# A change to a kernel

A Trainium2 kernel in raw Bass. Each change is traced through the code before it is run; then its result is given, and at the end why.

## The inputs

From the reference program:

~~~python
D_MODEL = 1024
BATCH = 1
SEQ = 1024
DEPTH = 2
DEC_BATCH = 8
DEC_SEQ = 8
PAST_LEN = 1024
PAGE_SIZE = 128
N_A_LAYERS = DEPTH // 2
N_B_LAYERS = DEPTH - N_A_LAYERS
N_HEADS = 16
HEAD_DIM = D_MODEL // N_HEADS
CONV_WIDTH = 3
D_FF = -(-8 * D_MODEL // (3 * 256)) * 256
PLE_DIM = 256
Q_BLOCK = 128
EPS = 1e-6
FORGET_BIAS_INIT = 3.0
kernel_name = "yoco_shortconv_forgetting_attn_step"
_drawn_inputs = setup_inputs
def setup_inputs(seed: int = 0) -> dict:
    key = jax.random.key(seed)
    ks = jax.random.split(key, 28)
    n_pages = PAST_LEN // PAGE_SIZE
    n_used = DEC_BATCH * n_pages
    n_pool = n_used + n_used // 4
    def nrm(k, shape, scale):
        return jax.random.normal(k, shape, jnp.float32) * scale
    return {
        'x_prompt': nrm(ks[0], (BATCH, SEQ, D_MODEL), 1.0),
        'x_sample': nrm(ks[1], (DEC_BATCH, DEC_SEQ, D_MODEL), 1.0),
        'state_conv': nrm(ks[2], (N_A_LAYERS, DEC_BATCH, CONV_WIDTH - 1, D_MODEL), 1.0),
        'cache_k': nrm(ks[3], (n_pool, PAGE_SIZE, N_HEADS, HEAD_DIM), 1.0),
        'cache_v': nrm(ks[4], (n_pool, PAGE_SIZE, N_HEADS, HEAD_DIM), 1.0),
        'cache_logf': jax.nn.log_sigmoid(FORGET_BIAS_INIT + nrm(ks[5], (n_pool, PAGE_SIZE, N_HEADS), 1.0)),
        'page_table': jax.random.permutation(ks[6], n_pool)[:n_used].reshape(DEC_BATCH, n_pages).astype(jnp.int32),
        'p_prompt': nrm(ks[7], (DEPTH, BATCH, SEQ, PLE_DIM), 1.0),
        'p_sample': nrm(ks[8], (DEPTH, DEC_BATCH, DEC_SEQ, PLE_DIM), 1.0),
        'norm_g': 1.0 + nrm(ks[9], (DEPTH, 4, D_MODEL), 0.02),
        'w_in': nrm(ks[10], (N_A_LAYERS, D_MODEL, 3 * D_MODEL), D_MODEL ** -0.5),
        'w_conv': nrm(ks[11], (N_A_LAYERS, CONV_WIDTH, D_MODEL), CONV_WIDTH ** -0.5),
        'w_out': nrm(ks[12], (N_A_LAYERS, D_MODEL, D_MODEL), D_MODEL ** -0.5),
        'g_kv': 1.0 + nrm(ks[13], (D_MODEL,), 0.02),
        'w_k': nrm(ks[14], (D_MODEL, D_MODEL), D_MODEL ** -0.5),
        'w_v': nrm(ks[15], (D_MODEL, D_MODEL), D_MODEL ** -0.5),
        'w_f': nrm(ks[16], (D_MODEL, N_HEADS), D_MODEL ** -0.5),
        'b_f': FORGET_BIAS_INIT + nrm(ks[17], (N_HEADS,), 0.1),
        'w_q': nrm(ks[18], (N_B_LAYERS, D_MODEL, D_MODEL), D_MODEL ** -0.5),
        'w_o': nrm(ks[19], (N_B_LAYERS, D_MODEL, D_MODEL), D_MODEL ** -0.5),
        'w_gate': nrm(ks[20], (DEPTH, D_MODEL, D_FF), D_MODEL ** -0.5),
        'w_up': nrm(ks[21], (DEPTH, D_MODEL, D_FF), D_MODEL ** -0.5),
        'w_down': nrm(ks[22], (DEPTH, D_FF, D_MODEL), D_FF ** -0.5),
        'w_ple': nrm(ks[23], (DEPTH, PLE_DIM, D_MODEL), PLE_DIM ** -0.5),
        'w_ple_gate': nrm(ks[24], (DEPTH, D_MODEL, D_MODEL), D_MODEL ** -0.5),
    }
def setup_inputs(seed=0):
    import zlib
    import numpy as np
    out = dict(_drawn_inputs(seed))
    spreads = {}
    factors = {'g_kv': 2.74}
    for name, (base, spread) in spreads.items():
        noise = np.random.default_rng([zlib.crc32(name.encode()), seed]).standard_normal(out[name].shape)
        drawn = base * np.exp(spread * noise) if base else spread * noise
        out[name] = __import__('jax').numpy.asarray(drawn.astype(out[name].dtype))
    for name, factor in factors.items():
        out[name] = (out[name] * factor).astype(out[name].dtype)
    return out
~~~

## The kernel

This version passes the check below. Parts that the changes do not touch are left out, as marked.

~~~python
from contextlib import ExitStack
import concourse.bass as bass
from concourse import mybir
F32 = mybir.dt.float32
F32R = mybir.dt.float32r
I32 = mybir.dt.int32
ALU = mybir.AluOpType
ACT = mybir.ActivationFunctionType
AX_X = mybir.AxisListType.X
ds = bass.ds
P = 128
D = 1024
C = D // P
SEQ = 1024
NB, NQ = 8, 8
NS = NB * NQ
T = SEQ + NS
# ... lines 18 to 24 left out
TILES = [(0, 384), (384, 384), (768, T - 768)]
NT = len(TILES)
# ... lines 27 to 31 left out
SLAB0, BLK0 = {}, {}
_s = _b = 0
for _name, _ns, _nb in STAGES:
    SLAB0[_name], BLK0[_name] = _s, _b
    _s, _b = _s + _ns, _b + _nb
SLABS, BLKS = _s, _b
RAWS = 3
HLS = 2
ACCS = 2 * NT
# ... lines 41 to 43 left out
XS0 = {"in": 0, "ffn0": 3, "pg0": 6, "kvq": 9, "o": 12, "ffn1": 15, "pg1": 18}
# ... lines 45 to 47 left out
JOINT = {"out": 0, "o": 1}
ROW_G, ROW_KV, ROW_CONV, ROW_STATE, NVEC = 0, 8, 9, 12, 28
REG = C * T * 4
B0 = 16640
A_H, A_XH, A_XL, A_Y, A_G = (B0 + i * REG for i in range(5))
A_RAW = B0 + 5 * REG
A_WH = A_RAW + RAWS * 4096
A_STG = A_WH + HLS * 4096
A_RB = A_STG + 8192
A_MISC = A_RB + 4352
def trunk(nc, ins, outs):
# ... lines 59 to 65 left out
    def sb(name, shape, dt, off):
        return nc.alloc_sbuf_tensor_at(name, shape, dt, offset=off)
    h = sb("h", [P, C, T], F32, A_H)
    xs_hi = sb("xs_hi", [P, C, T], F32R, A_XH)
    xs_lo = sb("xs_lo", [P, C, T], F32R, A_XL)
# ... lines 71 to 74 left out
    raw = [sb(f"raw{i}", [P, 1024], F32, A_RAW + 4096 * i) for i in range(RAWS)]
    w_hi = [sb(f"w_hi{i}", [P, 1024], F32R, A_WH + 4096 * i) for i in range(HLS)]
    w_lo = [sb(f"w_lo{i}", [P, 1024], F32R, A_RAW + 4096 * i) for i in range(RAWS)]
    bgate = sb("bgate", [P, C, T], F32, A_Y)
    mix_hi = sb("mix_hi", [P, C, T], F32R, A_Y)
    zconv = sb("zconv", [P, C, T], F32, A_G)
    mix_lo = sb("mix_lo", [P, C, T], F32R, A_G)
# ... lines 82 to 89 left out
    rbB = sb("rbB", [P, T], F32, A_RB)
# ... lines 91 to 95 left out
    hsq = [sb(f"hsq{i}", [P, 4, 384], F32, A_G + 17408 + 6144 * i) for i in range(2)]
    hs = [sb(f"hs{i}", [P, 384], F32, A_G + 29696 + 1536 * i) for i in range(NT)]
    p_nat = sb("p_nat", [P, NTB, PLE], F32, A_G + 17408)
    pT_hi = sb("pT_hi", [P, 2, T], F32R, A_G)
    pT_lo = sb("pT_lo", [P, 2, T], F32R, A_G + 8704)
# ... lines 101 to 106 stand in the diff
    rows_out = [sb(f"rows_out{i}", [P, D], F32, A_STG + 4096 * i) for i in range(2)]
# ... lines 108 to 179 left out
    with ExitStack() as ctx:
        psum = ctx.enter_context(nc.psum_tensor("psum", [P, 8, 512], F32))
        def sem(name):
            return ctx.enter_context(nc.semaphore(name))
        def acc(b, t):
            return psum[:, 3 * (b % 2) + t, 0:TILES[t][1]]
        raw_landed = [sem(f"raw_landed{i}") for i in range(RAWS)]
        hi_ready = sem("hi_ready")
        lo_ready = sem("lo_ready")
        slab_used = sem("slab_used")
        acc_ready = sem("acc_ready")
        acc_free = sem("acc_free")
# ... lines 192 to 203 left out
        xs_hi_ready, xs_ready = sem("xs_hi_ready"), sem("xs_ready")
        tile_squared, tile_summed = sem("tile_squared"), sem("tile_summed")
        tok_sum, tok_std = sem("tok_sum"), sem("tok_std")
        tok_ready, row_ready = sem("tok_ready"), sem("row_ready")
        y_scaled, row_kept = sem("y_scaled"), sem("row_kept")
# ... lines 209 to 215 stand in the diff
        conv_tr, conv_rows_done, conv_stored = sem("conv_tr"), sem("conv_rows_done"), sem("conv_stored")
# ... lines 217 to 222 left out
        ple_added = sem("ple_added")
# ... lines 224 to 283 left out
        def ready(blk, t, two=False, second=0):
            return blk * NT + (2 * t + second + 1 if two else second * NT + t + 1)
# ... lines 286 to 299 left out
        def _(sp):
            def cols(w, c0, n=P, k=C):
# ... lines 302 to 308 stand in the diff
                sp.dma_start(raw[slot][:, :].rearrange("p (k n) -> p k n", k=k), src)\
                    .then_inc(raw_landed[slot], 16)
            def plain(name, w, skip=0, take=C):
                for m in range(skip, take):
                    load(SLAB0[name] + m, cols(w, m * P), C, P)
# ... lines 314 to 388 left out
        def _(pool):
# ... lines 390 to 410 left out
            pool.wait_ge(conv_rows_done, 2)
# ... lines 412 to 439 stand in the diff
                pool.wait_ge(acc_ready, NT * (BLK0[f"pp{layer}"] - C))
                for tb, (t0, n) in enumerate(TOKB):
# ... lines 442 to 448 stand in the diff
                    pool.wait_ge(tr_act, tr0 + tb + 1)
# ... lines 450 to 453 left out
            pool.wait_ge(acc_free, ACCS + NT * (BLK0["k"] + 8))
# ... lines 455 to 544 left out
            pool.wait_ge(pt_ready, HEADG * H)
# ... lines 546 to 552 stand in the diff
            pool.wait_ge(rows_stored[1], 16 * NTB)
            pool.wait_ge(conv_stored, 32)
            pool.wait_ge(f_stored, 32)
# ... lines 556 to 566 stand in the diff
                if gain is None:
                    A(out[:, :], src[:, :], ACT.Copy).then_inc(hi_ready, 1)
                else:
# ... lines 570 to 572 left out
                    ins.then_inc(hi_ready, 1)
            def hi_run(n, count, gain=None):
                for j in range(n, n + count):
                    hi(j, gain)
            def block_squares(name, src, m, done, count):
                act_e.wait_ge(done, count)
                p = PQ[name]
                if m >= 3:
                    act_e.wait_ge(psq_added, 7 * p + m - 2)
                dst = SSUM[name] if m == 0 else PSQ[name][m % 2]
                A(dst[:, :], src[:, m, :], ACT.Square).then_inc(psq_ready, 1)
            def norm(name, seq, xs0, raw_split=False):
                s0, pending = STEP0[name], None
                for k, (kind, t) in enumerate(seq):
# ... lines 587 to 604 left out
                    if kind == "pre":
                        def pending(s=s, t=t, t0=t0, n=n):
                            act_e.wait_ge(rb_used, s + 1)
                            A(xs_hi[:, :, t0:t0 + n], xn[t % 2][:, :, 0:n], ACT.Copy).then_inc(xs_hi_ready, 1)
                    elif raw_split:
                        def pending(t=t, t0=t0, n=n):
                            act_e.wait_ge(h_ready, HR0[name] + t + 1)
                            A(xs_hi[:, :, t0:t0 + n], h[:, :, t0:t0 + n], ACT.Copy).then_inc(xs_hi_ready, 1)
                if pending is not None:
                    pending()
            def joint(name, y_, squares, post_row, pre_row, ffn_slab):
# ... lines 616 to 622 stand in the diff
                    A(dst[:, t0:t0 + n], acc(b0 + m, t), ACT.Square).then_inc(tile_squared, 1)
                    A(y_[:, m, t0:t0 + n], acc(b0 + m, t), ACT.Copy, scale=vecT[:, m, post_row:post_row + 1])\
                        .then_inc(acc_free, 1)
                def high(t, half):
                    t0, n = TILES[t]
                    act_e.wait_ge(h_dve, 6 * b + 2 * t + half + 1)
                    for c in range(4 * half, 4 * half + 4):
                        ins = A(xs_hi[:, c, t0:t0 + n], h[:, c, t0:t0 + n], ACT.Copy,
                                scale=vecT[:, c, pre_row:pre_row + 1])
                    ins.then_inc((xs_half, xs_hi_ready)[half], 1)
                def h_squares(t, half):
                    t0, n = TILES[t]
# ... lines 635 to 670 stand in the diff
                A(tok_dev[:, c:c + NT], psum[:, 6, c:c + NT], ACT.Sqrt, bias=eps_c[:, :], scale=1.0 / D)\
                    .then_inc(tok_std, 1)
            def keep_row(q):
                t0, n = TILES[q % 6 - NT]
                act_e.wait_ge(row_ready, q + 1)
                A(rbB[:, t0:t0 + n], psum[:, 7, 0:n], ACT.Copy).then_inc(row_kept, 1)
# ... lines 677 to 694 left out
            A(vecT[:, :, :].rearrange("p c n -> p (c n)"), psum[:, 6, 0:C * NVEC], ACT.Copy).then_inc(vec_done, 1)
# ... lines 696 to 698 left out
            with act_e.Fori(0, C // 2) as i:
                for u in range(2):
                    for j in range(3):
                        hi(3 * u + j + 1, None, i, 6)
# ... lines 703 to 708 stand in the diff
                    .then_inc(conv_rows_done, 1)
            act_e.wait_ge(conv_stored, 32)
            joint("out", y_mix, psq, ROW_G + 1, ROW_G + 2, SLAB0["ffn0"])
            def ffn(layer):
                name = f"ffn{layer}"
                n0, b0 = SLAB0[name], BLK0[name]
                def gate_up(n, blk, chunk, par, i=None, first=False):
                    for j in range(2):
                        two = first and j == 0
# ... lines 718 to 731 stand in the diff
                            A(hid_hi[par][:, j, t0:t0 + nn], act[:, t0:t0 + nn], ACT.Copy)\
# ... lines 733 to 748 left out
            def ple(layer):
# ... lines 750 to 761 left out
                def split_hi(t):
                    t0, n = TILES[t]
                    act_e.wait_ge(ple_added, NT * (C - 1) + t + 1)
                    A(xs_hi[:, :, t0:t0 + n], h[:, :, t0:t0 + n], ACT.Copy).then_inc(xs_hi_ready, 1)
                for m in range(C):
# ... lines 767 to 772 stand in the diff
                        if q >= NT:
                            act_e.wait_ge(ple_added, q + 1 - NT)
# ... lines 775 to 781 stand in the diff
                    block_squares("n_kv", h, C - 1, ple_added, NT * C)
# ... lines 783 to 909 left out
        def _(dve):
# ... lines 911 to 913 left out
            def lo(n, gain=None, i=None, per=0):
                part_hi, part = w_hi[n % HLS], raw[n % RAWS]
                out = w_lo[n % RAWS]
                dve.wait_ge(hi_ready, n + 1 if i is None else i * per + (n + 1))
                if gain is None:
                    V.tensor_tensor(out[:, :], part[:, :], part_hi[:, :].bitcast(F32), ALU.subtract).then_inc(lo_ready, 1)
                else:
                    for c in range(C):
                        k = slice(c * P, (c + 1) * P)
                        ins = V.scalar_tensor_tensor(out[:, k], part[:, k], vecT[:, c, gain:gain + 1],
                                                     part_hi[:, k].bitcast(F32), ALU.mult, ALU.subtract)
                    ins.then_inc(lo_ready, 1)
# ... lines 926 to 928 left out
            def tile_ready(blk, t, last=False, two=False, second=0):
                dve.wait_ge(acc_ready, ready(blk, t, two, second))
                if last:
                    dve.sem_inc(slab_used, 1)
# ... lines 933 to 968 left out
            def add_squares(name, m):
                p = PQ[name]
                dve.wait_ge(psq_ready, 8 * p + m + 1)
                if m >= 2:
                    dve.wait_ge(psq_added, 7 * p + m - 1)
                V.tensor_tensor(SSUM[name][:, :], SSUM[name][:, :], PSQ[name][m % 2][:, :], ALU.add)\
                    .then_inc(psq_added, 1)
# ... lines 976 to 1059 left out
            def plain(name, dst, gain_next, scale=None, gain=None, squares=None, after=None, skip=0,
                      scale_of=None):
                n0, b0 = SLAB0[name], BLK0[name]
                for m in range(C):
# ... lines 1064 to 1067 left out
                    elif gain_next != "none":
                        lo_run(n0 + m + 1, 1, gain_next)
# ... lines 1070 to 1076 stand in the diff
                            V.scalar_tensor_tensor(dst[:, m, t0:t0 + n], acc(b0 + m, t), scale, rbB[:, t0:t0 + n],
                                                   ALU.mult, ALU.mult).then_inc(acc_free, 1)
# ... lines 1079 to 1084 left out
            def inverse_dev(q):
                c = tok_col(q)
                dve.wait_ge(tok_std, q + 1)
                V.reciprocal(tok_inv[:, c:c + NT], tok_dev[:, c:c + NT]).then_inc(tok_ready, 1)
            def joint(name, y_, squares, pre_row, xs0):
# ... lines 1090 to 1105 stand in the diff
                    t0, n = TILES[t]
# ... lines 1107 to 1149 stand in the diff
                n0, b0, c0 = SLAB0[name], BLK0[name], layer * 22
                def gate_up(slab, blk, chunk, par, i=None, first=False):
                    for j in range(2):
                        two = first and j == 0
                        if not first:
                            lo(slab + 2 * j + 1, None, i, 12)
# ... lines 1156 to 1171 stand in the diff
                                .then_inc(gated, 1)
                        for t, (t0, n) in enumerate(TILES):
# ... lines 1174 to 1193 stand in the diff
                                V.tensor_tensor(hid_lo[par][:, j, t0:t0 + n], act[:, t0:t0 + n],
                                                hid_hi[par][:, j, t0:t0 + n].bitcast(F32), ALU.subtract)\
# ... lines 1196 to 1221 left out
            def ple(layer):
# ... lines 1223 to 1244 left out
                for m in range(C):
                    if n0 + m + 1 < SLABS:
                        lo_run(n0 + m + 1, 1, ROW_KV if n0 + m + 1 == SLAB0["k"] else None)
                    for t, (t0, n) in enumerate(TILES):
# ... lines 1249 to 1254 left out
                        dve.wait_ge(ple_mul, q + 1)
# ... lines 1256 to 1261 stand in the diff
                        add_squares("n_kv", m - 1)
# ... lines 1263 to 1274 stand in the diff
                dve.wait_ge(rb_ready, k + 1)
                dve.sem_inc(rb_used, 1)
# ... lines 1277 to 1457 left out
        def _(pe):
            M = nc.tensor.matmul
            def three(out, wh, wl, xh, xl, first, last):
                M(out, wh, xh, start=first, stop=False)
                M(out, wh, xl, start=False, stop=False)
                return M(out, wl, xh, start=False, stop=last)
            def slab(n, i=None, per=0):
                pe.wait_ge(lo_ready, n + 1 if i is None else i * per + (n + 1))
            def weights(n, k):
                return w_hi[n % HLS][:, k], w_lo[n % RAWS][:, k]
            def tile_in_parts(blocks, xh, xl, xs0, t):
                t0, n = TILES[t]
                pe.wait_ge(xs_hi_ready, xs0 + t + 1)
                for out, sl in blocks:
                    for c in range(C):
                        wh, wl = weights(sl, slice(c * P, (c + 1) * P))
                        M(out, wh, xh[:, c, t0:t0 + n], start=c == 0, stop=False)
                        M(out, wl, xh[:, c, t0:t0 + n], start=False, stop=False)
                pe.wait_ge(xs_ready, xs0 + t + 1)
                for out, sl in blocks:
                    for c in range(C):
# ... lines 1479 to 1487 stand in the diff
                        for c in range(C):
                            wh, wl = weights(sl, slice(c * P, (c + 1) * P))
                            ins = three(acc(par, t), wh, wl, xh[:, c, t0:t0 + n], xl[:, c, t0:t0 + n],
                                        c == 0, c == C - 1)
                        ins.then_inc(acc_ready, 1)
# ... lines 1493 to 1545 left out
            def plain(name, xh, xl, xs0=None, after=None, start=0, stop=C, after_tile=None):
                for m in range(start, stop):
                    slab(SLAB0[name] + m)
                    block8(BLK0[name] + m, m, SLAB0[name] + m, xh, xl, xs0, after_tile)
                    if after:
                        after(m)
# ... lines 1552 to 1569 left out
            def token_sums(q, src):
# ... lines 1571 to 1573 left out
                for j, off in enumerate(tok_blocks(t)):
                    c = tok_col(q, j)
# ... lines 1576 to 1582 stand in the diff
                token_sums(6 * b + NT + t, hs[t])
            def token_rows(q):
                b, k = q // 6, q % 6
                pe.wait_ge(tok_ready, q + 1)
                if 0 < k <= NT:
                    pe.wait_ge(y_scaled, 6 * b + 2 * k)
                elif q:
                    pe.wait_ge(row_kept, NT * b + k - NT)
                for j, off in enumerate(tok_blocks(q % NT)):
                    c = tok_col(q, j)
# ... lines 1593 to 1614 stand in the diff
                        wh, wl = weights(n + u, slice(c * P, (c + 1) * P))
                        M(acc(blk + u, t), wh, xs_hi[:, c, t0:t0 + nn], start=c == 0, stop=False)
                        M(acc(blk + u, t), wl, xs_hi[:, c, t0:t0 + nn], start=False, stop=False)
                def low(u, t):
                    t0, nn = TILES[t]
                    for c in range(C):
                        wh, _ = weights(n + u, slice(c * P, (c + 1) * P))
                        ins = M(acc(blk + u, t), wh, xs_lo[:, c, t0:t0 + nn], start=False, stop=c == C - 1)
# ... lines 1623 to 1671 stand in the diff
                        slab(n + s, i, 12)
                        for m in range(4):
                            for t, (t0, nn) in enumerate(TILES):
                                pe.wait_ge(acc_free, blk * NT + ((4 * s + m) * NT + t + 1))
# ... lines 1676 to 1687 left out
            def ple(layer):
# ... lines 1689 to 1701 left out
                for m in range(C):
# ... lines 1703 to 1710 left out
                    for t, (t0, n) in enumerate(TILES):
# ... lines 1712 to 1714 left out
                        for c in range(C):
                            wh, wl = weights(n0 + m, slice(c * P, (c + 1) * P))
                            ins = three(acc(1, t), wh, wl, xs_hi[:, c, t0:t0 + n], xs_lo[:, c, t0:t0 + n], c == 0, c == C - 1)
                        ins.then_inc(acc_ready, 1)
# ... lines 1719 to 1725 stand in the diff
            plain("k", xs_hi, xs_lo, XS0["kvq"], after_tile=kv_squares)
            pe.wait_ge(wf_lo_s, 1)
            pe.wait_ge(rb_used, STEP0["n_kv"] + NT)
# ... lines 1729 to 1958 left out
# ... lines 1959 to 1966 stand in the diff
            pe.wait_ge(acc_free, ACCS + NT * BLKS)
# ... lines 1968 to 1979 left out
    arrays, ins, outs = {}, [], []
# ... lines 1981 to 1989 left out
~~~

## The check

Each version is built for the chip and then run in the instruction-level simulator with its race detector on. The run must end, and the outputs must be finite and agree with the reference within bounds. A version can fail by a data race, a semaphore race, a deadlock, NaN or inf, wrong values, a read of memory that it has not written, or a refusal by the build. The simulator fills memory that was never written with NaN and refuses most reads of bytes that still belong to an earlier tile. The race detector takes semaphore waits and drains, with what follows from them, as order. Queue order serves between TensorE's matmuls and transposes, except in the row-tile case below; on another engine it does not order a compute instruction's write after an earlier compute instruction's read, whatever the distance. It also counts as data races, when nothing orders them, two engines on one PSUM bank and 32-partition quadrant, reads included; two matmuls from different row tiles of one tiling mode into one bank and quadrant; and two Pool instructions in which different Q7 cores both read or both write the same 16 partitions, the cores being counted from each operand's start partition. A wait on an engine's compute instruction covers its earlier compute instructions. Most reads of SBUF or PSUM bytes last written under another tensor's name are refused, padding included.

## Change 1, to the kernel above

~~~diff
--- before.py
+++ after.py
@@ -101,6 +101,7 @@
     wp_hi = sb("wp_hi", [P, 2, 1024], F32R, A_G + 17408)
     wp_lo = sb("wp_lo", [P, 2, 1024], F32R, A_G + 25600)
     hid_hi = [sb(f"hid_hi{i}", [P, 2, T], F32R, A_G + 17408 * i) for i in range(2)]
+    up_raw = sb("up_raw", [P, T], F32, A_G + 8704)
     sig = [sb(f"sig{i}", [P, 2, T], F32, A_G + 17408 * i) for i in range(2)]
     hid_lo = [sb(f"hid_lo{i}", [P, 2, T], F32R, A_G + 17408 * i + 8704) for i in range(2)]
     act = sb("act", [P, T], F32, A_STG)
@@ -209,7 +210,7 @@
         h_dve = sem("h_dve")
         xs_half = sem("xs_half")
         hsq_ready, hsq_summed = sem("hsq_ready"), sem("hsq_summed")
-        gated = sem("gated")
+        gate_taken, gate_scaled, gated = sem("gate_taken"), sem("gate_scaled"), sem("gated")
         conv_step = sem("conv_step")
         z_hi = sem("z_hi")
         mix_ready = sem("mix_ready")
@@ -302,7 +303,9 @@
                 return w[:, ds(c0, n)].rearrange("(k p) n -> p k n", p=P)
             def load(n, src, k, width, i=None, per=0):
                 slot = n % RAWS
-                if i is not None:
+                if n in (SLAB0["ffn0"] + 1, SLAB0["ffn1"] + 1) and i is None:
+                    sp.wait_ge(acc_ready, ready(BLK0["out" if n < SLAB0["o"] else "o"] + 6, 2, True))
+                elif i is not None:
                     sp.wait_ge(slab_used, i * per + n)
                 elif n >= RAWS:
                     sp.wait_ge(slab_used, n)
@@ -412,28 +415,11 @@
             pool.dma_start(conv_prompt[0, 0], conv_rows[0:2, :]).then_inc(conv_stored, 16)
             pool.dma_start(conv_sample[0].rearrange("b t d -> (b t) d"), conv_rows[2:2 + 2 * NB, :])\
                 .then_inc(conv_stored, 16)
-            def joint(b, ffn_slab):
-                pool.wait_ge(hi_ready, ffn_slab + 2)
-                nc.gpsimd.tensor_tensor(w_lo[(ffn_slab + 1) % RAWS][:, :], raw[(ffn_slab + 1) % RAWS][:, :],
-                                        w_hi[(ffn_slab + 1) % HLS][:, :].bitcast(F32), ALU.subtract).then_inc(lo_ready, 1)
-                pool.wait_ge(lo_ready, ffn_slab + 2)
-                for t, (t0, n) in enumerate(TILES):
-                    done = 15 * b + 5 * t
-                    for half in range(2):
-                        x = hsq[half]
-                        pool.wait_ge(hsq_ready, 6 * b + 2 * t + half + 1)
-                        nc.gpsimd.tensor_tensor(x[:, 0:2, 0:n], x[:, 0:2, 0:n], x[:, 2:4, 0:n], ALU.add)\
-                            .then_inc(hsq_summed, 1)
-                        pool.wait_ge(hsq_summed, done + 2 * half + 1)
-                        if half == 0:
-                            nc.gpsimd.tensor_tensor(hs[t][:, 0:n], x[:, 0, 0:n], x[:, 1, 0:n], ALU.add)\
-                                .then_inc(hsq_summed, 1)
-                            pool.wait_ge(hsq_summed, done + 2)
-                            continue
-                        nc.gpsimd.tensor_tensor(x[:, 0, 0:n], x[:, 0, 0:n], x[:, 1, 0:n], ALU.add).then_inc(hsq_summed, 1)
-                        pool.wait_ge(hsq_summed, done + 4)
-                        nc.gpsimd.tensor_tensor(hs[t][:, 0:n], hs[t][:, 0:n], x[:, 0, 0:n], ALU.add).then_inc(hsq_summed, 1)
-                        pool.wait_ge(hsq_summed, done + 5)
+            def joint(ffn_slab):
+                pool.wait_ge(hi_ready, ffn_slab + 1)
+                nc.gpsimd.tensor_tensor(w_lo[ffn_slab % RAWS][:, :], raw[ffn_slab % RAWS][:, :],
+                                        w_hi[ffn_slab % HLS][:, :].bitcast(F32), ALU.subtract).then_inc(lo_ready, 1)
+                pool.wait_ge(lo_ready, ffn_slab + 1)
             def ffn(layer):
                 pool.wait_ge(h_dve, 6 * layer + 6)
                 pool.memset(y[:, :, :], 0.0).then_inc(y_zero, 1)
@@ -442,7 +428,7 @@
                     src = p_prompt[layer, 0, t0:t0 + n, :] if tb < 8 else \
                         p_sample[layer].rearrange("b t d -> (b t) d")
                     pool.dma_start(p_nat[0:n, tb, :], src).then_inc(p_landed, 16)
-            joint(0, SLAB0["ffn0"])
+            joint(SLAB0["ffn0"])
             ffn(0)
             def store_rows(tr0, prompt, sample):
                 for tb, (t0, n) in enumerate(TOKB):
@@ -546,7 +532,7 @@
             pool.wait_ge(v_stored, 16 * 8)
             with pool.Fori(0, NB) as b:
                 load_v(b)
-            joint(1, SLAB0["ffn1"])
+            joint(SLAB0["ffn1"])
             ffn(1)
             store_rows(TR_Y, y_prompt[0], y_sample.rearrange("b t d -> (b t) d"))
             pool.wait_ge(rows_stored[0], 16 * (NTB + 1))
@@ -556,11 +542,14 @@
         @block.scalar
         def _(act_e):
             A = nc.scalar.activation
-            def hi(n, gain=None, i=None, per=0):
+            def hi(n, gain=None, i=None, per=0, multiplied=None):
                 out, src = w_hi[n % HLS], raw[n % RAWS]
                 if i is None:
                     act_e.wait_ge(raw_landed[n % RAWS], n // RAWS * 16 + 16)
-                    act_e.wait_ge(slab_used, n + 1)
+                    if multiplied is None:
+                        act_e.wait_ge(slab_used, n + 1)
+                    else:
+                        act_e.wait_ge(acc_ready, multiplied)
                 else:
                     act_e.wait_ge(raw_landed[n % RAWS], i * (per // RAWS * 16) + (n // RAWS * 16 + 16))
                     act_e.wait_ge(slab_used, i * per + (n + 1))
@@ -616,7 +605,7 @@
                 b, n0, b0 = JOINT[name], SLAB0[name], BLK0[name]
                 def take(m, t):
                     t0, n = TILES[t]
-                    act_e.wait_ge(acc_ready, ready(b0 + m, t))
+                    act_e.wait_ge(acc_ready, ready(b0 + m, t) if m < 6 else ready(b0 + 6, t, True, m - 6))
                     if m >= 3:
                         act_e.wait_ge(tile_summed, 21 * b + NT * (m - 3) + t + 1)
                     dst = ssum if m == 0 else squares[m % 2]
@@ -635,36 +624,53 @@
                     if t:
                         act_e.wait_ge(hsq_summed, 15 * b + 5 * (t - 1) + (2, 5)[half])
                     A(hsq[half][:, :, 0:n], h[:, 4 * half:4 * half + 4, t0:t0 + n], ACT.Square).then_inc(hsq_ready, 1)
-                for m in range(C):
-                    hi(n0 + m + 1)
+                def first_taken(u, t):
+                    t0, n = TILES[t]
+                    act_e.wait_ge(acc_ready, ready(b0 + 8, t, True, u))
+                    A((act, up_raw)[u][:, t0:t0 + n], acc(u, t), ACT.Copy).then_inc(acc_free, 1)
+                for m in range(6):
+                    if name == "o" or m:
+                        hi(n0 + m + 1)
                     for t in range(NT):
-                        if m < C - 1:
-                            take(m, t)
+                        take(m, t)
+                hi(n0 + 7)
                 A(warm[:, b:b + 1], eps_c[:, :], ACT.Sqrt)
+                take(6, 0)
                 take(7, 0)
                 deviation(6 * b)
+                take(6, 1)
                 take(7, 1)
+                high(0, 0)
                 deviation(6 * b + 1)
-                high(0, 0)
+                hi(ffn_slab, multiplied=ready(b0 + 6, 2, True))
+                take(6, 2)
+                high(0, 1)
+                hi(ffn_slab + 1, multiplied=ready(b0 + 6, 2, True, 1))
                 take(7, 2)
-                hi(ffn_slab + 1)
                 deviation(6 * b + 2)
-                high(0, 1)
                 h_squares(0, 0)
                 h_squares(0, 1)
                 high(1, 0)
+                first_taken(0, 0)
+                first_taken(1, 0)
                 high(1, 1)
+                high(2, 0)
+                first_taken(0, 1)
+                first_taken(1, 1)
+                high(2, 1)
+                hi(ffn_slab + 2, multiplied=ready(b0 + 8, 2, True))
+                first_taken(0, 2)
+                first_taken(1, 2)
+                hi(ffn_slab + 3, multiplied=ready(b0 + 8, 2, True, 1))
                 h_squares(1, 0)
-                high(2, 0)
-                high(2, 1)
                 h_squares(1, 1)
+                deviation(6 * b + 3)
                 h_squares(2, 0)
-                deviation(6 * b + 3)
                 h_squares(2, 1)
                 keep_row(6 * b + 3)
-                hi(ffn_slab + 2)
                 deviation(6 * b + 4)
                 keep_row(6 * b + 4)
+                deviation(6 * b + 5)
             def deviation(q):
                 act_e.wait_ge(tok_sum, q + 1)
                 c = tok_col(q)
@@ -703,6 +709,7 @@
                     act_e.wait_ge(conv_step, i * (2 * CONV_STEPS) + (u + 1) * CONV_STEPS)
                     m = i * 2 + u
                     A(mix_hi[:, ds(m, 1), :], zconv[:, ds(m, 1), :], ACT.Copy).then_inc(z_hi, 1)
+            hi_run(SLAB0["out"] + 1, 1)
             for j in range(2):
                 act_e.wait_ge(conv_tr, j + 1)
                 A(conv_rows[:, 512 * j:512 * j + 512], psum[0:2 + 2 * NB, 6 + j, :], ACT.Copy)\
@@ -718,14 +725,14 @@
                         if not first:
                             hi(n + 2 * j + 1, None, i, 12)
                         for t, (t0, nn) in enumerate(TILES):
-                            if two and t == 2:
-                                deviation(6 * layer + 5)
-                                keep_row(6 * layer + 5)
-                            act_e.wait_ge(acc_free, blk * NT + (ACCS + 2 * j * NT + t + 1))
+                            if two:
+                                if t == 2:
+                                    keep_row(6 * layer + 5)
+                                act_e.wait_ge(gate_scaled, NT * layer + t + 1)
+                            else:
+                                act_e.wait_ge(acc_free, blk * NT + (ACCS + 2 * j * NT + t + 1))
                             A(sig[par][:, j, t0:t0 + nn], act[:, t0:t0 + nn], ACT.Sigmoid).then_inc(sig_ready, 1)
-                        if two:
-                            hi(n + 3)
-                        else:
+                        if not two:
                             hi(n + 2 * j + 2, None, i, 12)
                         for t, (t0, nn) in enumerate(TILES):
                             act_e.wait_ge(act_ready, chunk * NT + (j * NT + t + 1))
@@ -767,6 +774,8 @@
                     if n0 + m + 1 < SLABS:
                         nxt = n0 + m + 1
                         hi(nxt, ROW_KV if nxt == SLAB0["k"] else None)
+                    if layer == 0 and m == C - 1:
+                        block_squares("n_kv", h, C - 2, ple_added, NT * (C - 1))
                     for t, (t0, n) in enumerate(TILES):
                         q = (layer * C + m) * NT + t
                         act_e.wait_ge(acc_ready, NT * (b0 + 2 * m + 1) + t + 1)
@@ -775,7 +784,7 @@
                         A(act[:, t0:t0 + n], acc(b0 + 2 * m + 1, t), ACT.Sigmoid).then_inc(ple_sig, 1)
                         if layer == 0 and m == C - 1 and t:
                             split_hi(t - 1)
-                    if layer == 0 and m:
+                    if layer == 0 and 0 < m < C - 1:
                         block_squares("n_kv", h, m - 1, ple_added, NT * m)
                 if layer == 0:
                     split_hi(NT - 1)
@@ -1070,7 +1079,7 @@
                     for t, (t0, n) in enumerate(TILES):
                         if scale_of and m == 0:
                             scale_of(t)
-                        tile_ready(b0 + m, t, t == NT - 1)
+                        tile_ready(b0 + m, t, t == NT - 1 and not (scale_of and m == 0))
                         if scale is None:
                             V.tensor_copy(dst[:, m, t0:t0 + n], acc(b0 + m, t)).then_inc(acc_free, 1)
                         else:
@@ -1090,16 +1099,16 @@
                 b, n0, b0 = JOINT[name], SLAB0[name], BLK0[name]
                 def sum_tile(m, t):
                     t0, n = TILES[t]
-                    dve.wait_ge(tile_squared, 24 * b + NT * m + t + 1)
+                    dve.wait_ge(tile_squared, 24 * b + (NT * m + t + 1 if m < 6 else 18 + 2 * t + m - 5))
                     if m >= 2:
-                        dve.wait_ge(tile_summed, 21 * b + NT * (m - 2) + t + 1)
+                        dve.wait_ge(tile_summed, 21 * b + (NT * (m - 2) + t + 1 if m < 7 else 15 + 2 * t + 1))
                     V.tensor_tensor(ssum[:, t0:t0 + n], ssum[:, t0:t0 + n], squares[m % 2][:, t0:t0 + n], ALU.add)\
                         .then_inc(tile_summed, 1)
                 def scaled(t, half):
                     t0, n = TILES[t]
                     k = slice(4 * half, 4 * half + 4)
                     dve.wait_ge(row_ready, 6 * b + t + 1)
-                    dve.wait_ge(acc_free, ACCS + ready(b0 + 7, t))
+                    dve.wait_ge(acc_free, ACCS + ready(b0 + 6, t, True, 1))
                     rb = psum[:, 7, 0:n].rearrange("p (o n) -> p o n", o=1).broadcast_to([P, 4, n])
                     V.tensor_tensor(y_[:, k, t0:t0 + n], y_[:, k, t0:t0 + n], rb, ALU.mult).then_inc(y_scaled, 1)
                 def added(t, half):
@@ -1107,43 +1116,77 @@
                     k = slice(4 * half, 4 * half + 4)
                     dve.wait_ge(y_scaled, 6 * b + 2 * t + half + 1)
                     V.tensor_tensor(h[:, k, t0:t0 + n], h[:, k, t0:t0 + n], y_[:, k, t0:t0 + n], ALU.add).then_inc(h_dve, 1)
-                def low(t):
+                def low(t, chunks=range(C)):
                     t0, n = TILES[t]
-                    dve.wait_ge(xs_hi_ready, xs0 + t + 1)
-                    for c in range(C):
+                    if chunks[0] == 0:
+                        dve.wait_ge(xs_half, NT * b + t + 1)
+                    if chunks[-1] == C - 1:
+                        dve.wait_ge(xs_hi_ready, xs0 + t + 1)
+                    for c in chunks:
                         ins = V.scalar_tensor_tensor(xs_lo[:, c, t0:t0 + n], h[:, c, t0:t0 + n],
                                                      vecT[:, c, pre_row:pre_row + 1],
                                                      xs_hi[:, c, t0:t0 + n].bitcast(F32), ALU.mult, ALU.subtract)
-                    ins.then_inc(xs_ready, 1)
-                for m in range(C - 1):
+                    if chunks[-1] == C - 1:
+                        ins.then_inc(xs_ready, 1)
+                for m in range(6):
                     lo(n0 + m + 1)
                     for t in range(NT):
                         tile_ready(b0 + m, t, t == NT - 1)
                         if m:
                             sum_tile(m, t)
-                lo(n0 + C)
+                def h_sums(t):
+                    n, done = TILES[t][1], 15 * b + 5 * t
+                    for half in range(2):
+                        x = hsq[half]
+                        dve.wait_ge(hsq_ready, 6 * b + 2 * t + half + 1)
+                        V.tensor_tensor(x[:, 0:2, 0:n], x[:, 0:2, 0:n], x[:, 2:4, 0:n], ALU.add).then_inc(hsq_summed, 1)
+                        dve.wait_ge(hsq_summed, done + 2 * half + 1)
+                        if half == 0:
+                            V.tensor_tensor(hs[t][:, 0:n], x[:, 0, 0:n], x[:, 1, 0:n], ALU.add).then_inc(hsq_summed, 1)
+                            continue
+                        V.tensor_tensor(x[:, 0, 0:n], x[:, 0, 0:n], x[:, 1, 0:n], ALU.add).then_inc(hsq_summed, 1)
+                        dve.wait_ge(hsq_summed, done + 4)
+                        V.tensor_tensor(hs[t][:, 0:n], hs[t][:, 0:n], x[:, 0, 0:n], ALU.add).then_inc(hsq_summed, 1)
+                ffn_slab = n0 + 8
+                lo(n0 + 7)
+                sum_tile(6, 0)
                 sum_tile(7, 0)
                 inverse_dev(6 * b)
-                sum_tile(7, 1)
+                sum_tile(6, 1)
                 scaled(0, 0)
                 added(0, 0)
-                inverse_dev(6 * b + 1)
-                tile_ready(b0 + 7, 2, True)
+                sum_tile(7, 1)
                 scaled(0, 1)
                 added(0, 1)
+                inverse_dev(6 * b + 1)
+                tile_ready(b0 + 6, 2, True, True)
+                scaled(1, 0)
+                scaled(1, 1)
+                sum_tile(6, 2)
+                low(0, range(4))
+                tile_ready(b0 + 6, 2, True, True, 1)
+                dve.wait_ge(lo_ready, ffn_slab + 1)
+                lo(ffn_slab + 1)
+                low(0, range(4, C))
                 sum_tile(7, 2)
-                scaled(1, 0)
                 added(1, 0)
-                scaled(1, 1)
                 added(1, 1)
                 inverse_dev(6 * b + 2)
-                low(0)
                 scaled(2, 0)
                 scaled(2, 1)
+                low(1)
                 added(2, 0)
                 added(2, 1)
-                low(1)
                 low(2)
+                h_sums(0)
+                tile_ready(b0 + 8, 2, True, True)
+                lo(ffn_slab + 2)
+                h_sums(1)
+                inverse_dev(6 * b + 3)
+                tile_ready(b0 + 8, 2, True, True, 1)
+                lo(ffn_slab + 3)
+                h_sums(2)
+                inverse_dev(6 * b + 4)
             joint("out", y_mix, psq, ROW_G + 2, XS0["ffn0"])
             def ffn(layer):
                 name = f"ffn{layer}"
@@ -1156,16 +1199,16 @@
                         for t, (t0, n) in enumerate(TILES):
                             if two:
                                 if t == 1:
-                                    tile_ready(blk, 2, True, True)
-                                    lo(slab + 2)
-                                inverse_dev(6 * layer + NT + t)
+                                    inverse_dev(6 * layer + NT + 2)
                                 dve.wait_ge(row_kept, NT * layer + t + 1)
-                            tile_ready(blk + 2 * j, t, t == NT - 1 and not two, two)
+                                dve.wait_ge(acc_free, blk * NT + (ACCS + 2 * t + 2))
+                                V.tensor_tensor(act[:, t0:t0 + n], act[:, t0:t0 + n], rbB[:, t0:t0 + n], ALU.mult)\
+                                    .then_inc(gate_scaled, 1)
+                                continue
+                            tile_ready(blk + 2 * j, t, t == NT - 1)
                             dve.wait_ge(hid_ready, chunk * NT + (j * NT + t + 1))
                             V.tensor_tensor(act[:, t0:t0 + n], acc(2 * j, t), rbB[:, t0:t0 + n], ALU.mult)\
                                 .then_inc(acc_free, 1)
-                        if two:
-                            tile_ready(blk, 2, True, True, 1)
                         for t, (t0, n) in enumerate(TILES):
                             dve.wait_ge(sig_ready, chunk * NT + (j * NT + t + 1))
                             V.tensor_tensor(act[:, t0:t0 + n], act[:, t0:t0 + n], sig[par][:, j, t0:t0 + n], ALU.mult)\
@@ -1174,20 +1217,22 @@
                             dve.wait_ge(gated, chunk * (2 * NT) + (j * 2 * NT + t + 1))
                             V.tensor_tensor(act[:, t0:t0 + n], act[:, t0:t0 + n], rbB[:, t0:t0 + n], ALU.mult)\
                                 .then_inc(gated, 1)
-                        if two:
-                            lo(slab + 3)
-                        else:
+                        if not two:
                             lo(slab + 2 * j + 2, None, i, 12)
-                        dve.wait_ge(acc_free, blk * NT + (ACCS + (2 * j + 1) * NT))
+                        if not two:
+                            dve.wait_ge(acc_free, blk * NT + (ACCS + (2 * j + 1) * NT))
                         for t in range(NT + 1):
                             if t < NT:
                                 t0, n = TILES[t]
-                                tile_ready(blk + 2 * j + (0 if two else 1), t, t == NT - 1 and not two, two, 1 if two else 0)
+                                if not two:
+                                    tile_ready(blk + 2 * j + 1, t, t == NT - 1)
                                 dve.wait_ge(gated, chunk * (2 * NT) + (j * 2 * NT + NT + t + 1))
-                                V.tensor_tensor(act[:, t0:t0 + n], act[:, t0:t0 + n], acc(2 * j + 1, t), ALU.mult)\
+                                V.tensor_tensor(act[:, t0:t0 + n], act[:, t0:t0 + n],
+                                                up_raw[:, t0:t0 + n] if two else acc(2 * j + 1, t), ALU.mult)\
                                     .then_inc(act_ready, 1)
                                 dve.wait_ge(act_ready, chunk * NT + (j * NT + t + 1))
-                                dve.sem_inc(acc_free, 1)
+                                if not two:
+                                    dve.sem_inc(acc_free, 1)
                             if t > 0:
                                 t0, n = TILES[t - 1]
                                 dve.wait_ge(hid_hi_ready, chunk * NT + (j * NT + t))
@@ -1256,6 +1301,8 @@
                         dve.sem_inc(acc_free, 2)
                         V.tensor_tensor(h[:, m, t0:t0 + n], h[:, m, t0:t0 + n], act[:, t0:t0 + n], ALU.add)\
                             .then_inc(ple_added, 1)
+                        if layer == 0 and m == C - 1 and t == 0:
+                            add_squares("n_kv", C - 2)
                         if layer == 0 and m == C - 1 and t:
                             split_lo(t - 1)
                     if layer == 0 and 1 < m < C - 1:
@@ -1263,12 +1310,13 @@
                 if layer == 0:
                     split_lo(NT - 1)
                     lo_run(SLAB0["k"] + 1, 1, ROW_KV)
-                    add_squares("n_kv", C - 2)
                     add_squares("n_kv", C - 1)
             ffn(0)
             ple(0)
             def kv_scale(t):
                 t0, n = TILES[t]
+                if t == 0:
+                    tile_ready(BLK0["k"], 2, True)
                 k = STEP0["n_kv"] + t
                 dve.wait_ge(std_ready, k + 1)
                 V.reciprocal(rbB[:, t0:t0 + n], psum[:, 6 + k % 2, 0:n]).then_inc(rb_ready, 1)
@@ -1479,9 +1527,12 @@
                         wh, _ = weights(sl, slice(c * P, (c + 1) * P))
                         ins = M(out, wh, xl[:, c, t0:t0 + n], start=False, stop=c == C - 1)
                     ins.then_inc(acc_ready, 1)
-            def block8(blk, par, sl, xh, xl, xs0=None, after_tile=None):
+            def block8(blk, par, sl, xh, xl, xs0=None, after_tile=None, behind_pair=None):
                 for t, (t0, n) in enumerate(TILES):
-                    pe.wait_ge(acc_free, blk * NT + (t + 1))
+                    if behind_pair is None:
+                        pe.wait_ge(acc_free, blk * NT + (t + 1))
+                    else:
+                        pe.wait_ge(acc_free, (blk - behind_pair) * NT + (2 * t + behind_pair + 1))
                     if xs0 is not None:
                         tile_in_parts([(acc(par, t), sl)], xh, xl, xs0, t)
                     else:
@@ -1576,7 +1627,7 @@
                     ins = M(psum[:, 6, c:c + 1], src[:, off:off + P], ones[:, 0:1], start=True, stop=True)
                 ins.then_inc(tok_sum, 1)
             def post_sums(b, t):
-                pe.wait_ge(tile_summed, 21 * b + NT * 6 + t + 1)
+                pe.wait_ge(tile_summed, 21 * b + 15 + 2 * t + 2)
                 token_sums(6 * b + t, ssum[:, TILES[t][0]:TILES[t][0] + TILES[t][1]])
             def pre_sums(b, t):
                 pe.wait_ge(hsq_summed, 15 * b + 5 * t + 5)
@@ -1593,22 +1644,26 @@
                     ins = M(psum[:, 7, off:off + P], tok_inv[:, c:c + 1].broadcast_to([P, P]), ident[:, :],
                             start=True, stop=True)
                 ins.then_inc(row_ready, 1)
-            def last_block(name, xh, xl):
-                b, blk, n = JOINT[name], BLK0[name] + 7, SLAB0[name] + 7
+            def last_pair(name, xh, xl):
+                b, blk, n = JOINT[name], BLK0[name] + 6, SLAB0[name] + 6
                 slab(n)
                 for t, (t0, nn) in enumerate(TILES):
-                    pe.wait_ge(acc_free, blk * NT + t + 1)
-                    for c in range(C):
-                        if t and c == 4:
-                            post_sums(b, t - 1)
-                        elif t == 1 and c == 7:
-                            token_rows(6 * b)
-                        wh, wl = weights(n, slice(c * P, (c + 1) * P))
-                        ins = three(acc(blk, t), wh, wl, xh[:, c, t0:t0 + nn], xl[:, c, t0:t0 + nn], c == 0, c == C - 1)
-                    ins.then_inc(acc_ready, 1)
+                    for u in range(2):
+                        if u and t:
+                            token_rows(6 * b + t - 1)
+                        elif u:
+                            slab(n + 1)
+                        pe.wait_ge(acc_free, (blk + u) * NT + t + 1)
+                        for c in range(C):
+                            if t and u == 0 and c == 4:
+                                post_sums(b, t - 1)
+                            wh, wl = weights(n + u, slice(c * P, (c + 1) * P))
+                            ins = three(acc(blk + u, t), wh, wl, xh[:, c, t0:t0 + nn], xl[:, c, t0:t0 + nn],
+                                        c == 0, c == C - 1)
+                        ins.then_inc(acc_ready, 1)
             def first_pair(layer):
                 name = f"ffn{layer}"
-                n, blk, xs0, q = SLAB0[name], BLK0[name], XS0[name], 6 * layer
+                n, blk, xs0 = SLAB0[name], BLK0[name], XS0[name]
                 def high(u, t, half):
                     t0, nn = TILES[t]
                     for c in range(4 * half, 4 * half + 4):
@@ -1623,49 +1678,48 @@
                     ins.then_inc(acc_ready, 1)
                 slab(n)
                 for t in range(NT):
-                    pe.wait_ge(acc_free, blk * NT + t + 1)
+                    pe.wait_ge(acc_free, blk * NT + 2 * t + 1)
                     pe.wait_ge(xs_half, NT * layer + t + 1)
                     high(0, t, 0)
-                    if t == 0:
-                        token_rows(q + 1)
-                        post_sums(layer, 2)
                     pe.wait_ge(xs_hi_ready, xs0 + t + 1)
                     high(0, t, 1)
                     if t == 0:
-                        token_rows(q + 2)
                         slab(n + 1)
                     elif t == 2:
-                        token_rows(q + 3)
                         pe.wait_ge(xs_ready, xs0 + t + 1)
                         low(0, t)
-                    pe.wait_ge(acc_free, (blk + 1) * NT + t + 1)
+                    pe.wait_ge(acc_free, blk * NT + 2 * t + 2)
                     high(1, t, 0)
                     high(1, t, 1)
-                    if t == 2:
-                        pre_sums(layer, 1)
-                    else:
+                    if t == 0:
+                        post_sums(layer, 2)
+                    if t < 2:
                         pe.wait_ge(xs_ready, xs0 + t + 1)
                         low(0, t)
                     low(1, t)
-                    if t == 1:
-                        pre_sums(layer, 0)
-                token_rows(q + 4)
-            plain("out", mix_hi, mix_lo, start=1, stop=C - 1)
+                    if t == 0:
+                        token_rows(6 * layer + 2)
+            plain("out", mix_hi, mix_lo, start=1, stop=C - 2)
             pe.wait_ge(conv_rows_done, 2)
-            last_block("out", mix_hi, mix_lo)
+            last_pair("out", mix_hi, mix_lo)
             def ffn(layer):
                 name = f"ffn{layer}"
                 n0, b0, c0 = SLAB0[name], BLK0[name], layer * 22
-                def last_row(par, t):
-                    if t == 0:
-                        pre_sums(layer, 2)
-                        token_rows(6 * layer + 5)
+                def pre_rows(u, t):
+                    q = 6 * layer + NT
+                    if u == 2:
+                        if t:
+                            token_rows(q + t - 1)
+                        pre_sums(layer, t)
+                    elif t == 0:
+                        token_rows(q + 2)
                 def gate_up(n, blk, i=None, first=False):
                     if first:
                         first_pair(layer)
                     for u in range(2 if first else 0, 4):
                         slab(n + u, i, 12)
-                        block8(blk + u, u, n + u, xs_hi, xs_lo, None, last_row if first and u == 2 else None)
+                        block8(blk + u, u, n + u, xs_hi, xs_lo, None, pre_rows if first else None,
+                               u - 2 if first else None)
                 def down(n, blk, chunks, par, i=None):
                     pe.wait_ge(hid_ready, chunks * NT + NT)
                     for s in range(2):
@@ -1719,7 +1773,7 @@
             ffn(0)
             ple(0)
             def kv_squares(m, t):
-                if m == 0 and t == 2:
+                if m == 1 and t == 0:
                     norm("n_kv", POST, (0, 1))
                 elif m == 1 and t == 1:
                     norm("n_kv", POST, (2,))
@@ -1959,8 +2013,8 @@
             sample_probs(NB - 1, na, nv)
             sample_pv(NB - 1, na, nv)
             out_back(NB - 1)
-            plain("o", xs_hi, xs_lo, XS0["o"], stop=C - 1)
-            last_block("o", xs_hi, xs_lo)
+            plain("o", xs_hi, xs_lo, XS0["o"], stop=C - 2)
+            last_pair("o", xs_hi, xs_lo)
             ffn(1)
             ple(1)
             pe.wait_ge(ple_added, 2 * C * NT)
~~~

### Trace

1. The diff, in order.
- New `up_raw` [P, T] at A_G + 8704; new semaphores `gate_scaled` and `gate_taken` (no printed use of the second).
- SP `load`: slab ffn+1 waits on `acc_ready`.
- Pool `joint` loses the `hsq` sums and splits slab ffn instead of ffn+1.
- ACT `hi` gains `multiplied`. Its `joint` takes blocks 6 and 7 tile by tile and copies the first gate/up pair into `act` and `up_raw`. `hi(out+1)` moves earlier.
- ACT and DVE `ffn`: first chunk reads the SBUF copies. n_kv squares 6 move earlier.
- DVE `joint`: new order, `h_sums`, split `low`. `kv_scale` releases slab k.
- PE: `last_pair`, new `first_pair`, `pre_rows`, `behind_pair`; kv norm moves to m=1, t=0.

2. Slots. `slab_used` carries an offset of 2: `hi(n)` waits for n+1 and needs slab n-2, `load(n)` waits for n and needs n-3. With s = n0+8 (ffn), load(s+1) overwrites slab n0+6, last multiplied in tile (6,2). `last_pair` signals (6,0),(7,0),(6,1),(7,1),(6,2),(7,2), so (6,2) is the fifth, and `ready(b0+6, 2, True)` is 3(b0+6)+5. That matches. `hi(s)` overwrites w_hi of n0+6 (fifth), `hi(s+1)` that of n0+7 (sixth), `hi(s+2)` that of s (fifth of the next pair, after `low(0,2)`), `hi(s+3)` that of s+1 (sixth). Load(s+2) waits for slab_used n0+10, reached at DVE's second `tile_ready(b0+6, ...)`. Each overwrite is behind its last reader.

3. Can Pool's increment of `lo_ready` for s overtake DVE's for n0+7? Pool waits `hi_ready` n0+9; ACT's `hi(s)` waits for (6,2), and PE passed `slab(n0+7)` before (7,0). DVE's increment is therefore earlier. DVE then waits `lo_ready, ffn_slab + 1` before `lo(ffn_slab+1)`. No semaphore race here. Slabs s+1, s+2, s+3 are split once each in `joint`, and `ffn` resumes at s+4 on both engines.

4. Accumulators. PE writes (8,0) behind free count blk*3+1, which with ACCS = 6 is take(6,0); (9,0) behind +2, take(7,0); (8,2) behind +5, (9,2) behind +6. ACT takes in that order. The next blocks use `(blk - behind_pair)*NT + 2t + behind_pair + 1`: u=2, t=1 asks for the third `first_taken`, u=3, t=1 for the fourth, matching (0,1) and (1,1). DVE at t=2 waits for ACCS+6 before it adds any free of its own, so increments of the two engines cannot be confused. First-chunk total is 6 + 3 + 3 = 12, as before.

5. Squares. `tile_squared`: (6,0)=19, (7,0)=20, (6,1)=21, (7,2)=24, the order of ACT's takes. `tile_summed`: (5,2)=15, (6,0)=16, (7,0)=17, (7,2)=21. DVE's m=7 waits 16+2t, its predecessor; ACT's take(7,t) waits 12+t+1, the sum of (5,t), which last read that squares buffer. `post_sums` waits 17, 19, 21. Consistent.

6. Banks 6 and 7. Can `post_sums(b,1)` write bank 6 while ACT reads it? PE ran `token_rows(6b)` before (7,1), and that waits `tok_ready`, which follows ACT's read. `post_sums(2)` follows `token_rows(6b+1)`; each `pre_sums(t)` follows the preceding `token_rows`. Bank 7: k=1..3 wait `y_scaled` 6b+2, +4, +6; k=4, 5 wait `row_kept` 3b+1 and 3b+2. The PSUM page of the Trainium skill requires ordering by bank and quadrant, reads included; these waits supply it.

7. `up_raw` covers A_G+8704..13056, exactly `hid_lo[0][:, 0, :]`. Its first writer, `first_taken(1,0)`, waits for an `acc_ready` beyond `last_pair`, so PE's `mix_lo` reads are over. DVE reads it after acc_free 2t+2. The hid_lo write at t-1 comes after `act_ready` for the read of t-1. PE later reads under the name `hid_lo`, written last. `act` in layer 0 follows ACT's `conv_stored` wait. If squares or ssum share those bytes, `deviation(6b+2)` comes first and requires all 21 sums and PE's read. Layer 1's earlier A_STG storers lie in omitted lines.

8. `high(0,0)` overwrites xs_hi tile 0 in joint "o": it waits h_dve 6b+1, which needs row_ready 6b+1, issued after (7,0). Tile 1 needs the row issued after (6,1) and (7,1) were... checked: `token_rows(6b+1)` is at t=2, u=1, after (7,1). `low(0, range(4))` waits xs_half, so `added(0,0)` is complete; the upper half waits xs_hi_ready. xs_ready rises only on the second part.

9. `h_sums`: 5 increments per tile; waits 1, 3, 4 cover each in-place chain, and 3 covers the `hs` write at 2 since a wait covers earlier ones. ACT overwrites hsq behind 2 and 5. SBUF operands are legal on DVE.

10. Deadlock walk. PE (7,0) needs DVE `lo(n0+7)`, whose `hi` needs slab n0+5 only. PE at (6,1), c=4 needs sums of (6,0),(7,0): available. DVE `scaled(1,0)` needs `token_rows(6b+1)` before (7,2), which needs `deviation(6b+1)` and `inverse_dev`, both earlier in their queues. `first_pair` t=0 needs `low(0)`, then sum(7,2), all before `inverse_dev(6b+2)`. ACT `high(2,0)` needs `added(2,0)`, behind `low(1)`, behind `high(1,1)`: earlier on ACT. `hi(s+3)` needs load(s+3), slab_used s+3, behind `h_sums(0)`, whose squares ACT made earlier. `deviation(3)` needs PE u=2, t=0 and h_sums(0). `deviation(5)` needs h_sums(2); then DVE's t=1 inverse, PE's `token_rows(q+2)` at u=3, t=0, then ACT's `keep_row` at t=2. No cycle.

11. n_kv: ACT squares 6 waits ple_added 21 and psq_added 7p+4, both reached by m=6; DVE adds 6 inside m=7 after ACT issued it ahead of its tiles. `kv_scale(0)` waits for all three tiles of block k, which need nothing from kv scaling; norm (0,1) at m=1, t=0 needs slab k+1, split beforehand. slab_used rises once for slab k, provided `scale_of` belongs to k alone; the other callers are omitted.

12. Weighing. No printed count or order fails. The riskiest new access is ACT's write of `up_raw` and `act`, closed by `act_e.wait_ge(acc_ready, ready(b0 + 8, t, True, u))` and `dve.wait_ge(acc_free, blk * NT + (ACCS + 2 * t + 2))`. Residual risk is a layer-1 reader of A_STG in omitted lines. The forecast is a pass.

Verdict before the run: it passes the check (chance of passing: 80 in 100).

### Result

The version passed the check. It also gave the right result on a Trainium2 chip.

## Why change 1 passed

A near version deadlocked:

~~~text
DeadlockException: Deadlock detected!
simulate(): machine quiescent with 42 timeline(s) still parked — deadlock:
  core 0 I-10928: parked on SemWait { wait: SyncWait { sync_type: semaphore, id: 138, ant_name: Some("tile_summed"), wait_mode: sem_ge_imm, wait_value: Some(19), wait_reg: None }, receive_overhead_ns: 29 }
  core 0 I-1873: parked on SemWait { wait: SyncWait { sync_type: semaphore, id: 103, ant_name: Some("hi_ready"), wait_mode: sem_ge_imm, wait_value: Some(33), wait_reg: 
~~~

From that version to this one:

~~~diff
--- before.py
+++ after.py
@@ -1100,7 +1100,7 @@
                 def sum_tile(m, t):
                     t0, n = TILES[t]
-                    dve.wait_ge(tile_squared, 24 * b + NT * m + t + 1)
+                    dve.wait_ge(tile_squared, 24 * b + (NT * m + t + 1 if m < 6 else 18 + 2 * t + m - 5))
                     if m >= 2:
-                        dve.wait_ge(tile_summed, 21 * b + NT * (m - 2) + t + 1)
+                        dve.wait_ge(tile_summed, 21 * b + (NT * (m - 2) + t + 1 if m < 7 else 15 + 2 * t + 1))
                     V.tensor_tensor(ssum[:, t0:t0 + n], ssum[:, t0:t0 + n], squares[m % 2][:, t0:t0 + n], ALU.add)\
                         .then_inc(tile_summed, 1)
@@ -1628,5 +1628,5 @@
                 ins.then_inc(tok_sum, 1)
             def post_sums(b, t):
-                pe.wait_ge(tile_summed, 21 * b + NT * 6 + t + 1)
+                pe.wait_ge(tile_summed, 21 * b + 15 + 2 * t + 2)
                 token_sums(6 * b + t, ssum[:, TILES[t][0]:TILES[t][0] + TILES[t][1]])
             def pre_sums(b, t):
~~~

The riskiest place is the end of `joint`. The pair order makes squares and sums run (6,0), (7,0), (6,1), (7,1), (6,2), (7,2), and ACT stops at `deviation(6 * b)` after `take(7, 0)`. Counts that DVE and PE wait for must be reachable there: the code itself decides this, since a wait above the last possible increment never ends.

For b = 0, ACT has then made 20 squares. `18 + 2 * t + m - 5` asks 20 for (7,0). DVE has 17 sums after it, and `21 * b + 15 + 2 * t + 2` asks 17 for `post_sums(0, 0)`. So `tok_sum` rises, then `deviation` and `inverse_dev` run.

The near version kept the row-by-row counts. Its `sum_tile(7, 0)` waited for `NT * m + t + 1` = 22 squares, with ACT parked at 20. Its `post_sums(0, 0)` waited for `NT * 6 + t + 1` = 19 sums, with DVE stopped at 16. PE waits for DVE, DVE for ACT, ACT for PE. The message's `tile_summed` wait of 19 is, for b = 0, only `post_sums(0, 0)` in that version, because its `sum_tile(7, t)` asked 16 to 18. The `hi_ready` wait of 33 is likely Pool's `pool.wait_ge(hi_ready, ffn_slab + 1)`, a bystander; the stage table is left out.

The trace in hindsight. The forecast was right. Step 5 decided it, with squares 19, 20, 21, 24 and sum waits 17, 19, 21. Step 10 placed those counts in the queue walk, though it calls the sums "available" without walking the old counts. Steps 7 and 11 rested on left-out lines: layer-1 users of the staging bytes and the other callers with `scale_of`. The simulator pass settles both for that check. The chip's right result is a separate run and shows that the outputs came out correct there.

To carry over. When a change reorders the producers of a counting semaphore, recompute every consumer's threshold from the new order, and check that each is reachable before any wait of the producer that itself depends on that consumer.
